# A change to a kernel

A Trainium2 kernel in raw Bass. Each change is traced through the code before it is run; then its result is given, and at the end why.

## The inputs

From the reference program:

~~~python
D_MODEL = 1024
BATCH = 1
SEQ = 512
DEPTH = 2
N_MIXERS = 2
EPS = 1e-6
POOL_WINDOWS = (2, 4, 8, 16)
N_POOL_GROUPS = len(POOL_WINDOWS)
POOL_GROUP_DIM = D_MODEL // N_POOL_GROUPS
HEAD_DIM = 64
N_HEADS = D_MODEL // HEAD_DIM
D_ATTN = N_HEADS * HEAD_DIM
ATTN_PATTERNS = ((128, 1), (512, 4), (2048, 16))
N_ATTN_GROUPS = len(ATTN_PATTERNS)
HEAD_GROUPS = tuple(N_HEADS // N_ATTN_GROUPS + (1 if g < N_HEADS % N_ATTN_GROUPS else 0) for g in range(N_ATTN_GROUPS))
ROPE_THETA = 10000.0
D_FF = -(-8 * D_MODEL // (3 * 256)) * 256
N_POOL_LAYERS = (DEPTH + 1) // 2
N_ATTN_LAYERS = DEPTH // 2
NEG_INF = -1e30
MIX_WIDTH = D_MODEL
SGU_CHUNK = 128
SGU_WIDTH = MIX_WIDTH // 2
SGU_GROUPS = 4
SGU_GROUP_DIM = SGU_WIDTH // SGU_GROUPS
ATT_WIDTH = MIX_WIDTH - SGU_WIDTH
ATT_HEAD_DIM = 64
ATT_HEADS = ATT_WIDTH // ATT_HEAD_DIM
IDX_HEADS = 4
IDX_HEAD_DIM = 64
TOPK_MAX = 256
ROPE_THETA_2 = 500000.0
ROPE_FRACTION = 4
D_FF_2 = 2816
Q_BLOCK = 128
RMS_EPS = 1e-6
def setup_inputs(seed=0):
    out = dict(first_inputs(seed))
    for name, value in second_inputs(seed + 1).items():
        if name != "x":
            out[name + "_2"] = value
    return out
def setup_inputs(seed=0):
    import zlib
    import numpy as np
    out = dict(_drawn_inputs(seed))
    spreads = {}
    factors = {'ada_b_2': 3.999,
     'norm_ffn1_2': 8.0,
     'norm_mix_2': 6.584,
     'sgu_b_2': 8.0,
     'norm_ffn2_2': 8.0,
     'final_norm_2': 2.73}
    for name, (base, spread) in spreads.items():
        noise = np.random.default_rng([zlib.crc32(name.encode()), seed]).standard_normal(out[name].shape)
        drawn = base * np.exp(spread * noise) if base else spread * noise
        out[name] = __import__('jax').numpy.asarray(drawn.astype(out[name].dtype))
    for name, factor in factors.items():
        out[name] = (out[name] * factor).astype(out[name].dtype)
    return out
~~~

## The kernel

This version passes the check below. Parts that the changes do not touch are left out, as marked.

~~~python
from contextlib import ExitStack
import numpy as np
import concourse.bass as bass
from concourse import mybir
P = 128
S = 512
D = 1024
KC = D // P
NB = S // P
DFF = 2816
NF = DFF // P
HD = 64
EPS = 1e-6
NEG = -1e30
TAKEN = -3e38
SLAB = 1024
# ... lines 17 to 23 stand in the diff
ACT = mybir.ActivationFunctionType
ALU = mybir.AluOpType
AX_X = mybir.AxisListType.X
POOL_WINDOWS = (2, 4, 8, 16)
HEAD_GROUPS = ((0, 6), (6, 11), (11, 16))
TOPK = 128
# ... lines 30 to 35 stand in the diff
for _name, _n in (("norm_mix", 16), ("norm_ffn", 16), ("norm_final", 8), ("pool_scale", 8), ("c", 8),
                  ("f1", 16), ("mix2", 16), ("f2", 16), ("final2", 8)):
    VEC_ROWS[_name] = _at
    _at += _n
N_VEC = _at
# ... lines 41 to 81 left out
def two_pi_parts():
    left, parts = 2.0 * np.pi, []
    for bits in (9, 9, 9):
        e = np.floor(np.log2(left))
        step = 2.0 ** (e - bits + 1)
# ... lines 87 to 91 left out
def program(nc, x, norm_mix, norm_ffn, norm_final, pool_w_in, pool_w_group, pool_scale, pool_w_out,
# ... lines 93 to 95 left out
    with ExitStack() as ctx:
# ... lines 97 to 106 left out
        xT = place("xT", [P, KC, S])
# ... lines 108 to 113 left out
        ada_w = place("ada_w", [P, 2, 4, 512])
        ada_acc = place("ada_acc", [P, 512])
# ... lines 116 to 123 left out
        work = place("work", [P, 4, S])
        vec = place("vec", [P, N_VEC])
        adab = place("adab", [P, 2 * N_MOD * KC])
        mod = place("mod", [P, 2 * N_MOD * KC])
# ... lines 128 to 133 left out
        ada_cols = place("ada_cols", [P, S // 32])
# ... lines 135 to 139 left out
        quarter_sum = squares[:, 1, :]
        ada_turned = place("ada_turned", [P, S // 32, 32], at=sq_at)
        rstd_all = sumsq
        act_lo = place("act_lo", [P, NF, S], FR, at=reg)
        act_hi = place("act_hi", [P, NF, S], FR, at=reg + NF * S * 4)
# ... lines 145 to 210 left out
        bank = [ctx.enter_context(nc.psum_tensor(f"bank{i}", [P, S], F32)) for i in range(8)]
# ... lines 212 to 216 left out
        s_xin = [sem(f"x_{half}_columns_loaded") for half in ("first", "last")]
# ... lines 218 to 220 left out
        s_lo = sem("slab_lo_ready")
        s_used = sem("slab_used_by_pe")
        s_x = sem("x_chunk_ready")
# ... lines 224 to 236 left out
        s_alo = sem("act_lo_ready")
        s_adaload = [sem(f"ada_half{h}_loaded") for h in range(2)]
        s_adastep = sem("ada_partial_sum")
        s_adaturn = sem("ada_sum_turned")
        s_adacols = sem("ada_sum_by_quarters")
        s_adamm = sem("ada_reduced")
        s_mod = sem("modulation_ready")
# ... lines 244 to 292 left out
        s_gate = sem("gate_scaled_by_rstd")
        s_up = sem("up_scaled_by_rstd")
        s_wide = sem("rstd_in_sbuf")
# ... lines 296 to 311 left out
        s_mul = sem("gate_times_up_ready")
# ... lines 313 to 315 left out
        def kview(w):
            return w.rearrange("(k p) c -> p k c", p=P)
# ... lines 318 to 331 left out
        N0, R0 = {}, {}
# ... lines 333 to 353 left out
        def order(f):
            return BLOCKED.index(f)
# ... lines 356 to 376 left out
        OUT_BANK = {"pool_out": 4, "out0": 0, "out1": 0, "out2": 0}
# ... lines 378 to 448 left out
        def _(sp):
            def load(r, src, i=0, shape=None, wait=True):
                if r >= RAW and wait:
                    last = r - RAW
                    f = next((f for f in BLOCKED if 4 <= last - R0[f"ffn{f}"] < 44), None)
                    if f is None:
                        sp.wait_ge(s_lo, slab_of(last) + 1 + 4 * i)
                    else:
                        blocks_free(f, (last - R0[f"ffn{f}"]) % 4, (last - R0[f"ffn{f}"]) // 4 - 1)
                dst = raw[:, r % RAW, :].rearrange("p (k c) -> p k c", c=shape)
                return sp.dma_start(dst, src).then_inc(s_load[r % RAW], 16)
            def blocks_free(f, x, b):
                if x in (0, 3):
                    sp.wait_ge(s_lo, N0[f"ffn{f}"] + 4 + (1 if x == 0 else 6) + 7 * b)
                else:
                    sp.wait_ge(s_t, 40 * order(f) + (3 if x == 1 else 4) + 4 * b)
# ... lines 465 to 471 left out
            def load_ffn(f):
                nb = R0[f"ffn{f}"]
                g, u = kview(gate_of[f]), kview(up_of[f])
                if f in BLOCKED:
# ... lines 476 to 481 left out
                    with sp.Fori(0, NF // 2 - 2) as i:
                        for x in range(4):
                            half = x // 2
                            blocks_free(f, x, i)
                            load(nb + 4 + x, (g, u)[x % 2][:, 4 * half:4 * half + 4, bass.ds(i * 256 + 512, 256)], shape=256, wait=False)
# ... lines 487 to 502 left out
            halves = pairs_of(pool_w_out[0], 0, 4)
            load_list("pool_out", [halves[j ^ 1] for j in range(8)], 256)
# ... lines 505 to 508 left out
            for layer in range(2):
# ... lines 510 to 513 left out
                for j, src in enumerate(pairs_of(w, OFF_IQ, 1)):
                    load(nb + j, src, shape=256)
                nk = nb + 2
                sp.wait_ge(s_lo, slab_of(nk - RAW) + 1)
                dst = raw[:, nk % RAW, :].rearrange("p (k c) -> p k c", c=P)
                ikw = kview(w)[:, :, OFF_IK:OFF_IK + HD]
                sp.dma_start(dst[:, :, 0:HD], ikw).then_inc(s_load[nk % RAW], 16)
                sp.dma_start(dst[:, :, HD:HD + IDX_HEADS], kview(w)[:, :, OFF_IW:OFF_IW + IDX_HEADS]).then_inc(s_ik2, 16)
                sp.dma_start(dst[:, :, HD + IDX_HEADS:P], ikw[:, :, IDX_HEADS:HD]).then_inc(s_ik2, 16)
# ... lines 523 to 525 left out
                for j, src in enumerate(rest):
# ... lines 527 to 530 left out
            for b in range(NB):
                sp.wait_ge(s_ynat, b + 1)
                sp.wait_ge(s_ynat2, b + 1)
                sp.dma_start(out[0, b * P:(b + 1) * P, :], y_nat[:, b, :]).then_inc(s_out[b], 16)
            for b in range(NB):
# ... lines 536 to 557 stand in the diff
                        pool.dma_start(a1["masks"][:, (2 + g) * P:(3 + g) * P], masks_c[g, :, 0:P]).then_inc(s_phaseld, 16)
                    return
                l = m - 1
                pool.dma_start(a2["causal"][:], masks_c[3]).then_inc(s_phaseld, 16)
                pool.dma_start(a2["masks"][:, 0, 0:P], masks_c[3, :, 0:P]).then_inc(s_phaseld, 16)
                pool.dma_start(a2["sguw"][:], sgu_w_2[l].rearrange("g t s -> t g s")).then_inc(s_phaseld, 16)
                pool.dma_start(a2["bbc"][:].rearrange("p g t -> p (g t)"),
# ... lines 565 to 573 stand in the diff
                for n in range(nb + POOL_LO[0], nb + POOL_LO[1]):
                    pool.wait_ge(s_hi, n + 1)
                    if n == nb + POOL_LO[0]:
                        pool.wait_ge(s_lo, n)
                    nc.gpsimd.tensor_tensor(w_lo[:, n % SPL, :], raw_slab(n), w_hi[:, n % SPL, :].bitcast(F32),
                                            ALU.subtract).then_inc(s_lo, 1)
            for l in range(2):
                pool.dma_start(brows[0:N_MOD * KC, l, :],
                               ada_b_2[l].rearrange("(k p) -> k p", p=P)).then_inc(s_vecs2, 16)
            for name, v in (("norm_final", norm_final), ("final2", final_norm_2)):
# ... lines 584 to 599 stand in the diff
            pool.wait_ge(s_alo, ACT0[5] + NF)
            pool.dma_start(final_gain, final_norm_2[None, :].to_broadcast([P, D])).then_inc(s_gain, 16)
        PHASE_LD = [64, 64 + 64, 64 + 128]
        @block.scalar
        def _(act):
# ... lines 605 to 609 left out
            def split_hi(nb, i=0):
# ... lines 611 to 614 left out
                for m in (1, 2):
                    if nb == N0[f"proj{m}"] + 2:
                        act.wait_ge(s_ik2, 32 * m)
                if nb >= SPL:
                    act.wait_ge(s_used, nb - SPL + 1 + 4 * i)
                nc.scalar.activation(w_hi[:, nb % SPL, :], raw_slab(nb), ACT.Copy).then_inc(s_hi, 1)
            def square_chunk(q, k):
                if q == 5:
                    total, part, size = work[:, 0, :], work[:, 1 + (k - 1) % 2, :], gain_col("norm_final", k)
                else:
                    act.wait_ge(s_x, 8 * q + k + 1)
                    total, part, size = sumsq[:], sq[:, (k - 1) % 2, :], 1.0
                if k == 0:
                    if q and q != 5:
                        act.wait_ge(s_sd, nth(q - 1))
                    if q == 5:
                        act.wait_ge(s_alo, ACT0[1] + NF)
                    nc.scalar.activation(total, xT[:, 0, :], ACT.Square, scale=size).then_inc(s_sq, 1)
                else:
                    if k >= 3:
                        act.wait_ge(s_sum, sum_count(q, k - 2))
                    nc.scalar.activation(part, xT[:, k, :], ACT.Square, scale=size).then_inc(s_sq, 1)
# ... lines 637 to 639 left out
            def gained_hi(q, k):
                act.wait_ge(s_x, 8 * q + k + 1)
                r = GAIN_ROW[q] + k
                nc.scalar.activation(h_hi[:, k, :], xT[:, k, :], ACT.Identity, scale=vec[:, r:r + 1]).then_inc(s_hhi, 1)
# ... lines 644 to 657 left out
            def norm_tail(q, hname, shift):
# ... lines 659 to 668 left out
                for k in range(KC):
# ... lines 670 to 673 left out
                    else:
                        if k == 0:
                            act.wait_ge(s_mod, 18 if shift < 72 else 36)
                        nc.scalar.activation(h_hi[:, k, :], src, ACT.Identity,
                                             bias=mod[:, shift + k:shift + k + 1]).then_inc(s_hhi, 1)
# ... lines 679 to 685 left out
            def act_his(f, kk):
                m = N0[f"ffn{f}"] + 4 + 63
                act.wait_ge(s_mul, 22 * order(f) + 2 * kk + 2)
                if kk < 3:
                    act.wait_ge(s_lo, m + (1, 4, 6)[kk] + 1)
                else:
                    for c in (2 * kk, 2 * kk + 1):
                        act.wait_ge(s_used, m + (1, 2, 4, 5)[(c - 6) // 4] + 1)
                for c in (2 * kk, 2 * kk + 1):
                    nc.scalar.activation(act_hi[:, c, :], act_f[:, c, :], ACT.Copy).then_inc(s_ahi, 1)
            def blocked_ffn(f):
# ... lines 697 to 699 left out
                def product_hi(p, j, i):
# ... lines 701 to 708 left out
                    if p == 0 and j < 3 and isinstance(i, int) and i == 0:
                        if j == 2:
                            act.wait_ge(s_used, n + 4)
# ... lines 712 to 714 left out
                def sum_hi(x):
# ... lines 716 to 719 left out
                    for k in range(4):
                        add = shift_sums[:, l, which, k:k + 1] if x == 0 else mod[:, shift + 4 + k:shift + 5 + k]
                        nc.scalar.activation(s_tile[:, x, 0, k, :], sum_f[:, x, k, :], ACT.Identity, bias=add).then_inc(s_shi, 1)
                def body(p, i, last=False):
                    m, e, muls = n + 4 + 7 * p, 30 * o + 3 * p, 22 * o + 2 * (p + 1)
                    one = bank[(1 + p) % 2]
                    act.wait_ge(s_used, m + 1 + 14 * i)
                    act.wait_ge(s_mul, muls - 1 + 4 * i)
                    nc.scalar.activation(work[:, 0, :], one[:], ACT.Copy).then_inc(s_evac, 1)
                    product_hi(p, 3, i)
                    if last:
                        act_his(f, 0)
                    act.wait_ge(s_used, m + 2 + 14 * i)
                    act.wait_ge(s_mul, muls + 4 * i)
                    nc.scalar.activation(work[:, 1, :], bank[2][:], ACT.Copy).then_inc(s_evac, 1)
                    product_hi(p, 4, i)
                    act.wait_ge(s_used, m + 3 + 14 * i)
                    nc.scalar.activation(work[:, 2, :], one[:], ACT.Copy).then_inc(s_evac, 1)
                    product_hi(p, 5, i)
                    product_hi(p, 6, i)
                    act.wait_ge(s_comb, e + 1 + 6 * i)
                    nc.scalar.activation(work[:, 0, :], work[:, 0, :], ACT.Silu).then_inc(s_sil, 1)
                    if last:
                        act_his(f, 1)
                        split_hi(n + 74)
                        act_his(f, 2)
                        split_hi(n + 75)
                    else:
                        product_hi(p + 1, 0, i)
                        product_hi(p + 1, 1, i)
                    act.wait_ge(s_used, m + 7 + 14 * i)
                    nc.scalar.activation(work[:, 3, :], one[:], ACT.Silu).then_inc(s_sil, 1)
                    if not last:
                        product_hi(p + 1, 2, i)
# ... lines 754 to 771 left out
            def ffn(f, q_next):
                nb, at, dt, aa = N0[f"ffn{f}"], AT0[f"ffn{f}"], DT0[f"ffn{f}"], ACT0[f]
                def body(i, first=False):
                    split_hi(nb + 2, i)
                    split_hi(nb + 3, i)
                    if first:
                        deviation(2 * f + 1)
                    for c in range(2):
                        if f < 2:
                            act.wait_ge(s_gate, NF * f + c + 1 + 2 * i)
                            nc.scalar.activation(work[:, c, :], work[:, c, :], ACT.Silu).then_inc(s_actT, 1)
                        else:
                            act.wait_ge(s_used, nb + 2 + 4 * i)
                            nc.scalar.activation(work[:, c, :], bank[c][:], ACT.Silu).then_inc(s_actT, 1)
                    split_hi(nb + 4, i)
                    split_hi(nb + 5, i)
                    for c in range(2):
                        act.wait_ge(s_dveT, dt + c + 1 + 2 * i)
                        nc.scalar.activation(act_hi[:, bass.ds(i * 2 + c, 1), :], work[:, 2 + c:3 + c, :], ACT.Copy).then_inc(s_ahi, 1)
# ... lines 791 to 833 left out
            def project(m, groups, bufs):
# ... lines 835 to 845 left out
                for g, (slabs, tiles) in enumerate(groups + [(0, [])]):
# ... lines 847 to 909 left out
                    for kind, idx in tiles:
# ... lines 911 to 919 left out
                        if kind in ROTATED:
                            if kind == "ik":
                                rows = slice(HD, HD + IDX_HEADS)
# ... lines 923 to 928 left out
            def mix(m):
                t = ATT[m]
                u0, b_, nu, nh = t["u0"], a2, t["nu"], t["nh"]
# ... lines 932 to 980 left out
            def dilated_attention():
# ... lines 982 to 993 left out
                def o_out(h):
                    act.wait_ge(s_pv, h + 1)
                    dst = b_["oT"][HD * (h % 2):HD * (h % 2) + HD, h // 2, :]
                    src = bank[4 + h % 2][0:HD, :]
                    if h >= DILATED:
                        dst, src = dst.rearrange("p (j r) -> p j r", r=4), src.rearrange("p (r j) -> p j r", r=4)
# ... lines 1000 to 1119 left out
        def _(dve):
# ... lines 1121 to 1145 left out
            def rstd_columns(q):
                inv = sd4[:, 1, :]
                if q == 5:
                    first = sd4[:, 3, :]
# ... lines 1150 to 1189 left out
            def act_los(f, kk):
                for c in (2 * kk, 2 * kk + 1):
                    dve.wait_ge(s_ahi, ACT0[f] + c + 1)
                    V.tensor_tensor(act_lo[:, c, :], act_f[:, c, :], act_hi[:, c, :].bitcast(F32), ALU.subtract).then_inc(s_alo, 1)
            def blocked_ffn(f):
# ... lines 1195 to 1218 left out
                def product_lo(p, j, i):
# ... lines 1220 to 1222 left out
                    V.tensor_tensor(lo, src, hi.bitcast(F32), ALU.subtract).then_inc(s_lo, 1)
                def sum_lo(x):
# ... lines 1225 to 1228 left out
                    for k in range(4):
                        dve.wait_ge(s_shi, 10 * o + 4 * x + k + 1)
                        add = shift_sums[:, l, which, k:k + 1] if x == 0 else mod[:, shift + 4 + k:shift + 5 + k]
                        V.scalar_tensor_tensor(out=s_tile[:, x, 1, k, :], in0=sum_f[:, x, k, :], scalar=add,
                                               in1=s_tile[:, x, 0, k, :].bitcast(F32), op0=ALU.add, op1=ALU.subtract).then_inc(s_slo, 1)
                def body(p, i, last=False):
                    m, e, b = n + 4 + 7 * p, 30 * o + 3 * p, p + 1
                    one = bank[(1 + p) % 2]
                    sil = 22 * o + 2 * b
                    def add(at, src, j, copied):
                        dve.wait_ge(s_evac, e + copied + 6 * i)
                        dve.wait_ge(s_used, m + j + 1 + 14 * i)
                        V.tensor_tensor(work[:, at, :], work[:, at, :], src[:], ALU.add).then_inc(s_comb, 1)
                    def times(at, other, half):
                        dve.wait_ge(s_sil, sil + half + 1 + 4 * i)
                        dve.wait_ge(s_comb, e + 3 + 6 * i)
                        V.tensor_tensor(act_f[:, bass.ds(i * 4 + 2 * b, 2), 256 * half:256 * half + 256],
                                        work[:, at, :].rearrange("p (c s) -> p c s", c=2),
                                        work[:, other, :].rearrange("p (c s) -> p c s", c=2), ALU.mult).then_inc(s_mul, 1)
                    product_lo(p, 3, i)
                    weight_sum(p, 6, i)
                    product_lo(p, 4, i)
                    if last:
                        act_los(f, 0)
                    product_lo(p, 5, i)
                    add(0, bank[3], 3, 1)
                    product_lo(p, 6, i)
                    add(1, one, 4, 2)
                    if last:
                        act_los(f, 1)
                        split_lo(n + 74)
                    else:
                        weight_sum(p + 1, 1, i)
                        product_lo(p + 1, 0, i)
                    add(2, bank[2], 5, 3)
                    times(0, 2, 0)
                    if last:
                        act_los(f, 2)
                        split_lo(n + 75)
                    else:
                        product_lo(p + 1, 1, i)
                        weight_sum(p + 1, 2, i)
                        product_lo(p + 1, 2, i)
                        weight_sum(p + 1, 4, i)
                    times(3, 1, 1)
# ... lines 1274 to 1276 left out
                V.tensor_tensor(sum_f[:, 0], block(0, 256), block(4, 256), ALU.add).then_inc(s_ssum, 1)
# ... lines 1278 to 1289 left out
                for c in range(2):
                    dve.wait_ge(s_sil, 22 * o + c + 1)
                    dve.wait_ge(s_used, n + 4)
                    V.tensor_tensor(act_f[:, c, :], work[:, c, :], bank[2 + c][:], ALU.mult).then_inc(s_mul, 1)
# ... lines 1294 to 1297 left out
                with dve.Fori(0, 4) as i:
                    body(0, i)
                    body(1, i)
                body(0, 4)
# ... lines 1302 to 1310 stand in the diff
                        if k:
                            dve.wait_ge(s_adastep, 8 * done + k + 8 * i)
                        w = ada_w[:, half, j, :]
                        if k == 0:
                            ins = V.tensor_scalar(ada_acc[:], w, cact[:, 0:1], None, ALU.mult)
                        else:
# ... lines 1317 to 1326 stand in the diff
                        dve.wait_ge(s_spread, 2 * f + 2)
                        V.tensor_copy(rstd_all[:], bank[6][:]).then_inc(s_wide, 1)
                        dve.wait_ge(s_wide, f + 1)
                    if f < 2:
                        for c in range(2):
# ... lines 1332 to 1343 stand in the diff
                    if f < 2:
                        for c in range(2):
                            dve.wait_ge(s_used, nb + 4 + 4 * i)
                            V.tensor_tensor(work[:, 2 + c, :], bank[2 + c][:], rstd_all[:], ALU.mult).then_inc(s_up, 1)
                    for c in range(2):
                        dve.wait_ge(s_actT, at + c + 1 + 2 * i)
                        if f < 2:
                            dve.wait_ge(s_up, NF * f + c + 1 + 2 * i)
                            V.tensor_tensor(work[:, 2 + c, :], work[:, 2 + c, :], work[:, c, :], ALU.mult).then_inc(s_dveT, 1)
# ... lines 1353 to 1392 stand in the diff
                    else:
                        dve.wait_ge(s_used, nb + 44 + 11 * (half + 1))
                for s in range(22):
                    if f in BLOCKED and s + 3 < NF // 2:
# ... lines 1397 to 1408 stand in the diff
                            gained_lo(q_next, s - 12)
                if q_next is None:
                    dve.wait_ge(s_gain, 16)
                    for b in range(NB):
# ... lines 1413 to 1427 left out
            def modulation_gains(l):
                m = 72 * l
                dve.wait_ge(s_mod, 18 * (l + 1))
                for n, (vecname, sc) in enumerate((("f1", 8), ("mix2", 32), ("f2", 56))):
                    r = VEC_ROWS[vecname] + 8 * l
                    ins = V.scalar_tensor_tensor(out=coefs[:, l, n, :], in0=mod[:, m + sc:m + sc + 8], scalar=1.0,
                                                 in1=vec[:, r:r + 8], op0=ALU.add, op1=ALU.mult)
                    if l == 0 and n == 0:
                        link(ins)
                        V.tensor_tensor(coefs[:, 0, 0, :], coefs[:, 0, 0, :], gain("norm_final"), ALU.mult)
                for n, s in enumerate((0, 48)):
                    V.tensor_tensor(shift_sums[:, l, n, :], mod[:, m + s:m + s + 4], mod[:, m + s + 4:m + s + 8], ALU.add)
                V.tensor_scalar(coefs[:, l, 3, :], mod[:, m + 16:m + 24], 0.5, None, ALU.mult)
                link(V.tensor_scalar(coefs[:, l, 4, :], mod[:, m + 64:m + 72], 0.5, None, ALU.mult))
            def out_phase(name, q_next, gate):
                nb, dt = N0[name], DT0[name]
                for j in range(4):
# ... lines 1445 to 1447 left out
                    for c in (2 * j, 2 * j + 1):
                        dve.wait_ge(s_used, nb + 2 * j + 2)
# ... lines 1450 to 1479 left out
            def project(m, groups, bufs):
# ... lines 1481 to 1484 left out
                def scaled_values(tiles, masks=0):
                    first = post[0]
                    post[0] += len(tiles)
                    for n, (_, idx) in enumerate(tiles):
                        dve.wait_ge(s_postmm, first + n + 1)
                        if idx >= 2:
                            dve.wait_ge(s_post, first + n - 1)
# ... lines 1492 to 1527 left out
                        link(V.tensor_tensor(bufs["turned"][:], aux[:], bufs["cos"][:, 1, :], ALU.mult))
                        V.tensor_tensor(rot, rot, bufs["turned"][:], ALU.add).then_inc(s_rot, 1)
# ... lines 1530 to 1555 left out
                staged, taken, rotated, first = [0], [0], [0], 0
# ... lines 1557 to 1634 left out
            def sgu(m, bufs, g):
                dve.wait_ge(s_sgumm, 4 * (m - 1) + g + 1)
                dve.wait_ge(s_actT, AT0[f"proj{m}"] + TILE_U + g + 1)
                dst = work[:, g, :]
# ... lines 1639 to 1657 left out
            def mix(m, gate):
                t = ATT[m]
                u0, bufs, nu, nh = t["u0"], a2, t["nu"], t["nh"]
# ... lines 1661 to 1749 left out
            def dilated_attention():
# ... lines 1751 to 1802 left out
                for g, (lo, hi) in enumerate(HEAD_GROUPS):
                    last = V.tensor_tensor(coef[:, :, lo:hi], coef[:, :, lo:hi],
# ... lines 1805 to 1852 left out
            def gain(name, l=0):
                r = VEC_ROWS[name] + 8 * l
                return vec[:, r:r + 8]
            def window(j, n):
# ... lines 1857 to 1860 left out
                for step in range(g + 1):
                    sh, dst = 2 ** step, winA[:, step % 2, :]
# ... lines 1863 to 1927 left out
        def _(pe):
            T = nc.tensor
# ... lines 1930 to 1939 left out
            def first_pair(nb, banks, mh, ml, hi_ready, lo_ready, between=None):
                def both(k, parts):
                    hi, lo = slab(nb + k // 4, 256)
                    for c in range(2):
                        at = slice(c * P, (c + 1) * P)
                        dst, wh, wl = bank[banks[c]][:], hi[:, k % 4, at], lo[:, k % 4, at]
# ... lines 1946 to 1952 left out
                for k in range(KC + 1):
                    if k < KC:
                        if k % 4 == 0:
                            pe.wait_ge(s_lo, nb + k // 4 + 1)
# ... lines 1957 to 1963 left out
            def half_pair(nb, half, banks, mh, ml, ready=None, i=0, midway=None):
                hi, lo = slab(nb + half, 256)
                pe.wait_ge(s_lo, nb + half + 1 + 4 * i)
                order = [(c, j) for c in range(2) for j in range(4)]
                if ready is not None:
                    order = [(c, j) for j in range(4) for c in range(2)]
# ... lines 1970 to 1977 left out
                ins.then_inc(s_used, 1)
# ... lines 1979 to 2009 left out
            def mean(q):
                pe.wait_ge(s_x, 8 * (4 if q == 5 else q) + 4)
# ... lines 2012 to 2017 left out
            def blocked_ffn(f, hname):
# ... lines 2019 to 2026 left out
                def product(p, j, i):
                    m, e, b = n + 4 + 7 * p + j, 30 * o + 3 * p, p + 1
                    one = bank[(1 + p) % 2]
                    dst = (one, bank[2], one, bank[3], one, bank[2], one)[j]
                    pe.wait_ge(s_lo, m + 1 + 14 * i)
                    if j == 0:
                        pe.wait_ge(s_sil, 22 * o + 2 * b - 1 + 4 * i)
                    elif j == 1:
                        pe.wait_ge(s_mul, 22 * o + 2 * b - 1 + 4 * i)
                    elif j == 3:
                        pe.wait_ge(s_mul, 22 * o + 2 * b + 4 * i)
                    elif j == 6:
# ... lines 2039 to 2041 left out
                    if isinstance(i, int) and i == 0 and p == 0 and j in (1, 2, 4, 5):
                        pe.wait_ge(s_slo, 10 * o + {1: 4, 2: 8, 4: 9, 5: 10}[j])
                    hi, lo = (t.rearrange("p (k c) -> p k c", c=256) for t in product_slab(f, j))
                    mh, ml = moving(j)
                    for c in range(2):
                        at = slice(c * P, (c + 1) * P)
                        out_c = dst[:, c * 256:(c + 1) * 256]
                        for k in range(4):
                            T.matmul(out_c, hi[:, k, at], mh[:, k, :], start=j in (0, 1, 3) and c == 0 and k == 0, stop=False,
                                     skip_group_check=True)
                            T.matmul(out_c, hi[:, k, at], ml[:, k, :], start=False, stop=False, skip_group_check=True)
                            ins = T.matmul(out_c, lo[:, k, at], mh[:, k, :], start=False, stop=k == 3, skip_group_check=True)
                    ins.then_inc(s_used, 1)
# ... lines 2055 to 2060 left out
                with pe.Fori(1, 4) as i:
                    for p in range(2):
                        for j in range(7):
                            product(p, j, i)
                for p in range(2):
                    for j in range(7):
# ... lines 2067 to 2074 stand in the diff
                    q = 2 * f + 1
                    if first and f < 2:
                        pe.wait_ge(s_x, 8 * q + 6)
                    if first:
                        first_pair(nb, (0, 1), h_hi, h_lo, H0[hname], H0[hname])
                    else:
                        pair(nb, (0, 1), h_hi, h_lo, None, i)
                    if not first:
                        pe.wait_ge(s_dveT, dt + 2 * i)
                    if first and f < 2:
                        square_sums(q)
                        half_pair(nb + 2, 0, (2, 3), h_hi, h_lo, None, i)
                        spread(q)
                        half_pair(nb + 2, 1, (2, 3), h_hi, h_lo, None, i)
# ... lines 2089 to 2126 stand in the diff
                            ins = mm3(dst, hi[:, j, c * P:(c + 1) * P],
                                      lo[:, j, c * P:(c + 1) * P], mh, ml, kk == 0 and j == 0, signal and j == 1)
                        if signal and c < 3:
# ... lines 2130 to 2139 stand in the diff
                            for c in range(4):
                                ins = T.transpose(bank[4 + b][:, c * P:(c + 1) * P], xT[:, c, b * P:(b + 1) * P], ident)
                            ins.then_inc(s_first, 1)
                    down(half, 9)
                    down(half, 10, signal=True)
            def out_phase(name, mh, ml, ready, free, between=None):
                nb, dt = N0[name], DT0[name]
                for s, v in free:
                    pe.wait_ge(s, v)
                for j in range(4):
                    if j >= 2:
                        pe.wait_ge(s_x, free_x[name] + 2 * (j - 1))
                    first = OUT_BANK[name] + 2 * (j % 2)
                    if j == 0 and between is not None:
                        first_pair(nb, (first, first + 1), mh, ml, H0["attn0"], H0["attn0"], between)
                    else:
                        pair(nb + 2 * j, (first, first + 1), mh, ml, ready if j == 0 else None)
            free_x = {"pool_out": 8, "out0": 24, "out1": 56, "out2": 80}
            def project(m, groups, bufs, hname):
                nb, at = N0[f"proj{m}"], AT0[f"proj{m}"]
# ... lines 2160 to 2163 left out
                counts, turned = [], []
                def posts(tiles):
                    for kind, idx, tile in tiles:
# ... lines 2167 to 2174 left out
                        elif j >= 2:
# ... lines 2176 to 2200 left out
                for g, (slabs, tiles) in enumerate(groups):
                    if g >= 2:
                        pe.wait_ge(s_actT, at + counts[g - 2])
                        pe.wait_ge(s_dveT2, RO0[m] + turned[g - 2])
                    if m and g == 0:
                        first_pair(n, (0, 1), h_hi, h_lo, H0[hname], H0[hname])
                    elif slabs == 2:
                        for half in range(2):
                            if m == 0 and g < 2 and half == 0:
                                pe.wait_ge(s_x, 8 * 2 + 6 + 2 * g)
# ... lines 2211 to 2219 left out
                    else:
                        hi, lo = slab(n, P)
                        pe.wait_ge(s_lo, n + 1)
# ... lines 2223 to 2225 left out
                        ins.then_inc(s_used, 1)
# ... lines 2227 to 2237 left out
                    if m and g == 2:
                        pe.wait_ge(s_iwT, m)
                        rows = slice(HD, HD + IDX_HEADS)
# ... lines 2241 to 2299 left out
            def mix(m):
                t = ATT[m]
                u0, bufs, nu, nh = t["u0"], a2, t["nu"], t["nh"]
# ... lines 2303 to 2383 left out
            def dilated_attention():
                nh, bufs, n_steps = 16, a1, len(A0)
                pe.wait_ge(s_actT, AT0["out0"])
                def values(h):
# ... lines 2388 to 2398 left out
                    for k in (0, 2, 1, 3):
                        v = slice(k * P + HD * (h % 2), k * P + HD * (h % 2) + HD)
                        if h < DILATED:
                            dst, pt, fresh = slice(k * P, min(k + 2, NB) * P), slice(2 * k * P, min(2 * k + 2, 7) * P), k == 0
                        else:
                            dst, pt, fresh = slice(k * P, (k + 1) * P), slice(k * P, (k + 1) * P), True
# ... lines 2405 to 2540 left out
~~~

## The check

Each version is built for the chip and then run in the instruction-level simulator with its race detector on. The run must end, and the outputs must be finite and agree with the reference within bounds. A version can fail by a data race, a semaphore race, a deadlock, NaN or inf, wrong values, a read of memory that it has not written, or a refusal by the build. The simulator fills memory that was never written with NaN and refuses most reads of bytes that still belong to an earlier tile.

## Change 1, to the kernel above

~~~diff
--- before.py
+++ after.py
@@ -17,7 +17,7 @@
 RAW = 4
 SPL = 2
 POOL_LO = (10, 23)
-BLOCKED = (4, 5)
+BLOCKED = (2, 3, 4, 5)
 F32 = mybir.dt.float32
 FR = mybir.dt.float32r
 I32 = mybir.dt.int32
@@ -30,6 +30,9 @@
 SGU_GROUPS = 4
 IDX_HEADS = 4
 N_MOD = 9
+ADA_GATE_UP = {0: 0, 1: 15}
+ADA_DOWN = {0: range(10, 15), 1: range(25, 30), 2: range(30, 32), 3: range(32, 36)}
+ADA_UNITS = 2 * N_MOD
 OFF_U, OFF_VA, OFF_Q, OFF_K, OFF_V, OFF_IQ, OFF_IK, OFF_IW = 0, 512, 1024, 1536, 2048, 2560, 2816, 2880
 VEC_ROWS = {}
 _at = 0
@@ -536,22 +539,21 @@
                 sp.wait_ge(s_out[b], 16)
         @block.gpsimd
         def _(pool):
-            def ada_loads(f):
-                w = kview(ada_w_2[f // 2])
-                def halves(i, first=False):
+            def ada_loads(u0, u1):
+                def halves(u, i=0):
+                    w = kview(ada_w_2[u // ADA_UNITS])
                     for half in range(2):
-                        if not first:
-                            pool.wait_ge(s_adastep, 8 * (N_MOD * f - 1) + 4 * half + 4 + 8 * i)
-                        pool.dma_start(ada_w[:, half], w[:, 4 * half:4 * half + 4, bass.ds(i * 512 + (f % 2) * N_MOD * 512, 512)])\
+                        if u:
+                            pool.wait_ge(s_adastep, 8 * (u - 1) + 4 * half + 4 + 8 * i)
+                        pool.dma_start(ada_w[:, half], w[:, 4 * half:4 * half + 4, bass.ds(i * 512 + u % ADA_UNITS * 512, 512)])\
                             .then_inc(s_adaload[half], 16)
-                if f == 0:
-                    halves(0, True)
-                with pool.Fori(1 if f == 0 else 0, N_MOD) as i:
-                    halves(i)
+                halves(u0)
+                with pool.Fori(0, u1 - u0 - 1) as i:
+                    halves(u0 + 1, i)
             def mix_tables(m):
                 pool.wait_ge(s_used, N0[f"proj{m}"])
                 if m == 0:
-                    pool.wait_ge(s_adastep, 8 * N_MOD)
+                    pool.wait_ge(s_adastep, 8 * ADA_GATE_UP[1])
                     pool.dma_start(a1["cos"][:], rope_c.rearrange("p (n s) -> p n s", s=S)).then_inc(s_phaseld, 16)
                     pool.dma_start(a1["masks"][:, 0:3 * P], masks_c[0, :, 0:3 * P]).then_inc(s_phaseld, 16)
                     for g in (1, 2):
@@ -565,9 +567,9 @@
                                sgu_b_2[l].rearrange("g t -> (g t)")[None, :].to_broadcast([P, 4 * P]))\
                     .then_inc(s_phaseld, 16)
             def positions(m):
-                pool.wait_ge(s_adastep, 8 * N_MOD * (m + 2))
-                if 2 * m in BLOCKED:
-                    pool.wait_ge(s_used, N0[f"ffn{2 * m}"] + 74)
+                pool.wait_ge(s_used, N0[f"ffn{2 * m}"] + 74)
+                if m == 1:
+                    pool.wait_ge(s_adastep, 8 * ADA_DOWN[3][0])
                 pool.dma_start(side["ang"][:, 3, :].bitcast(I32), positions_2[0:1, :].to_broadcast([P, S])).then_inc(s_pos, 16)
             def project_lo(m):
                 nb = N0[f"proj{m}"]
@@ -584,16 +586,19 @@
                 r = VEC_ROWS[name]
                 pool.dma_start(vrows[r:r + KC, :], v.rearrange("(k p) -> k p", p=P)).then_inc(s_vecs2, 16)
             pool.wait_ge(s_win, 8)
-            ada_loads(0)
+            ada_loads(0, ADA_GATE_UP[1])
             mix_tables(0)
             pool.wait_ge(s_pv, ATT[1]["p0"])
-            ada_loads(1)
-            ada_loads(2)
+            ada_loads(ADA_GATE_UP[1], ADA_UNITS)
+            ada_loads(ADA_UNITS, ADA_DOWN[2][0])
+            pool.wait_ge(s_used, N0["ffn2"] + 74)
+            ada_loads(ADA_DOWN[2][0], ADA_DOWN[3][0])
             positions(1)
             mix_tables(1)
             project_lo(1)
             pool.wait_ge(s_pv, ATT[2]["p0"])
-            ada_loads(3)
+            pool.wait_ge(s_used, N0["ffn3"] + 74)
+            ada_loads(ADA_DOWN[3][0], 2 * ADA_UNITS)
             positions(2)
             mix_tables(2)
             project_lo(2)
@@ -1302,9 +1307,7 @@
                 body(1, 4, True)
             def ffn(f, q_next, gate):
                 nb, at, dt, aa = N0[f"ffn{f}"], AT0[f"ffn{f}"], DT0[f"ffn{f}"], ACT0[f]
-                late = 1 if f < 2 else 0
-                done = N_MOD * f - late
-                def ada_half(i, half):
+                def ada_half(done, half, i=0):
                     dve.wait_ge(s_adaload[half], 16 * (done + 1) + 16 * i)
                     for j in range(4):
                         k = 4 * half + j
@@ -1317,10 +1320,37 @@
                             ins = V.scalar_tensor_tensor(out=ada_acc[:], in0=w, scalar=cact[:, k:k + 1], in1=ada_acc[:],
                                                          op0=ALU.mult, op1=ALU.add)
                         ins.then_inc(s_adastep, 1)
+                def ada_sum(done, turned, i=0):
+                    dve.wait_ge(s_adastep, 8 * done + 8 + 8 * i)
+                    V.transpose(turned, ada_acc[:]).then_inc(s_adaturn, 1)
+                    dve.wait_ge(s_adaturn, done + 1 + i)
+                    V.tensor_reduce(ada_cols[:], turned.rearrange("p (b r) -> p b r", r=32), AX_X, ALU.add).then_inc(s_adacols, 1)
+                def ada_out(done, src, i=0):
+                    dve.wait_ge(s_adamm, done + 1 + i)
+                    for r in range(4):
+                        rows = slice(32 * r, 32 * r + 32)
+                        ins = V.tensor_tensor(mod[rows, bass.ds(i * 4 + 4 * done, 4)],
+                                              src[rows, 0:S // 32].rearrange("p (j r) -> p r j", r=4)[:, r, :],
+                                              adab[rows, bass.ds(i * 4 + 4 * done, 4)], ALU.add)
+                    ins.then_inc(s_mod, 1)
+                def ada_in_down(s):
+                    for n, u in enumerate(ADA_DOWN.get(f, ())):
+                        first = (1, 5, 9, 12, 16)[n] if len(ADA_DOWN[f]) > 4 else (1, 5, 12, 16)[n]
+                        half = int(first >= 9)
+                        if s == first + (3 if first == 9 else 4):
+                            ada_out(u, bank[4 if half else 0])
+                    for n, u in enumerate(ADA_DOWN.get(f, ())):
+                        first = (1, 5, 9, 12, 16)[n] if len(ADA_DOWN[f]) > 4 else (1, 5, 12, 16)[n]
+                        if s == first:
+                            ada_half(u, 0)
+                        if s == first + 1:
+                            ada_half(u, 1)
+                            ada_sum(u, work[:, 3, :])
                 def body(i, ada, first=False):
+                    done = ADA_GATE_UP.get(f, 0) - 1
                     split_lo(nb + 2, i)
                     if ada:
-                        ada_half(i, 0)
+                        ada_half(done, 0, i)
                     split_lo(nb + 3, i)
                     if first:
                         rstd_columns(2 * f + 1)
@@ -1332,12 +1362,8 @@
                             dve.wait_ge(s_used, nb + 2 + 4 * i)
                             V.tensor_tensor(work[:, c, :], bank[c][:], rstd_all[:], ALU.mult).then_inc(s_gate, 1)
                     if ada:
-                        ada_half(i, 1)
-                    if ada:
-                        dve.wait_ge(s_adastep, 8 * done + 8 + 8 * i)
-                        V.transpose(ada_turned[:].rearrange("p b r -> p (b r)"), ada_acc[:]).then_inc(s_adaturn, 1)
-                        dve.wait_ge(s_adaturn, done + 1 + i)
-                        V.tensor_reduce(ada_cols[:], ada_turned[:], AX_X, ALU.add).then_inc(s_adacols, 1)
+                        ada_half(done, 1, i)
+                        ada_sum(done, ada_turned[:].rearrange("p b r -> p (b r)"), i)
                     split_lo(nb + 4, i)
                     split_lo(nb + 5, i)
                     dve.wait_ge(s_alo, aa + 2 * i)
@@ -1353,40 +1379,21 @@
                         else:
                             dve.wait_ge(s_used, nb + 4 + 4 * i)
                             V.tensor_tensor(work[:, 2 + c, :], work[:, c, :], bank[2 + c][:], ALU.mult).then_inc(s_dveT, 1)
+                    if ada:
+                        ada_out(done, bank[7], i)
                     for c in range(2):
                         dve.wait_ge(s_ahi, aa + c + 1 + 2 * i)
                         V.tensor_tensor(act_lo[:, bass.ds(i * 2 + c, 1), :], work[:, 2 + c:3 + c, :],
                                         act_hi[:, bass.ds(i * 2 + c, 1), :].bitcast(F32), ALU.subtract).then_inc(s_alo, 1)
-                    if ada:
-                        dve.wait_ge(s_adamm, done + 1 + i)
-                        for r in range(4):
-                            rows = slice(32 * r, 32 * r + 32)
-                            ins = V.tensor_tensor(mod[rows, bass.ds(i * 4 + 4 * done, 4)],
-                                                  bank[5][rows, 0:S // 32].rearrange("p (j r) -> p r j", r=4)[:, r, :],
-                                                  adab[rows, bass.ds(i * 4 + 4 * done, 4)], ALU.add)
-                        ins.then_inc(s_mod, 1)
-                if f < 4:
-                    if f < 2:
-                        body(0, False, True)
-                    with dve.Fori(late, N_MOD + late) as i:
-                        body(i, True)
-                    with dve.Fori(N_MOD + late, NF // 2) as i:
-                        body(i, False)
-                elif f in BLOCKED:
+                if f in BLOCKED:
                     blocked_ffn(f)
                     nb += 30
                 else:
-                    with dve.Fori(0, NF // 2) as i:
-                        body(i, False)
+                    body(0, False, True)
+                    with dve.Fori(1, NF // 2) as i:
+                        body(i, True)
                 if f == 1:
                     modulation_gains(0)
-                if f == 2:
-                    dve.wait_ge(s_wide, 3)
-                    for k in range(KC):
-                        V.scalar_tensor_tensor(out=xT[:, k, :], in0=xT[:, k, :], scalar=gain("norm_final")[:, k:k + 1],
-                                               in1=rstd_all[:], op0=ALU.mult, op1=ALU.mult).then_inc(s_x, 1)
-                if f == 3:
-                    modulation_gains(1)
                 def down_done(half, c):
                     if c < 3:
                         dve.wait_ge(s_down, 6 * f + 3 * half + c + 1)
@@ -1397,12 +1404,20 @@
                         act_los(f, s + 3)
                     if s < 21:
                         split_lo(nb + 44 + s + 2)
+                    if f == 2 and 7 <= s < 11:
+                        dve.wait_ge(s_wide, 3)
+                        for k in (2 * s - 14, 2 * s - 13):
+                            V.scalar_tensor_tensor(out=xT[:, k, :], in0=xT[:, k, :], scalar=gain("norm_final")[:, k:k + 1],
+                                                   in1=rstd_all[:], op0=ALU.mult, op1=ALU.mult).then_inc(s_x, 1)
                     if f in (2, 4) and 15 <= s < 20:
                         rope_tables(f // 2, s - 15)
                     if 11 <= s < 15:
                         c = s - 11
                         down_done(0, c)
                         residual(c, bank[4 + c][:], gate)
+                    ada_in_down(s)
+                    if f == 3 and s == 20:
+                        modulation_gains(1)
                     if 12 <= s < 16 and q_next is not None:
                         add_square(q_next, s - 12)
                         if q_next in SCALED_AFTER:
@@ -2067,8 +2082,12 @@
                         product(p, j, 4)
             def ffn(f, hname):
                 nb, at, dt, aa = N0[f"ffn{f}"], AT0[f"ffn{f}"], DT0[f"ffn{f}"], ACT0[f]
-                late = 1 if f < 2 else 0
-                done = N_MOD * f - late
+                done = ADA_GATE_UP.get(f, 0) - 1
+                def ada_matmul(u, dst, i=0):
+                    pe.wait_ge(s_adacols, u + 1 + i)
+                    if u > 0 or not isinstance(i, int):
+                        pe.wait_ge(s_mod, u + i)
+                    T.matmul(dst[:, 0:S // 32], quarter_sum[:], ada_cols[:], start=True, stop=True).then_inc(s_adamm, 1)
                 def body(i, ada, first=False):
                     if not first:
                         pe.wait_ge(s_actT, at + 2 * i)
@@ -2089,38 +2108,31 @@
                     else:
                         pair(nb + 2, (2, 3), h_hi, h_lo, None, i)
                     if ada:
-                        pe.wait_ge(s_adacols, done + 1 + i)
-                        if f or not isinstance(i, int):
-                            pe.wait_ge(s_mod, done + i)
-                        T.matmul(bank[5][:, 0:S // 32], quarter_sum[:], ada_cols[:], start=True, stop=True).then_inc(s_adamm, 1)
+                        if isinstance(i, int):
+                            ada_matmul(done + i, bank[7])
+                        else:
+                            ada_matmul(done, bank[7], i)
                 if f in BLOCKED:
                     blocked_ffn(f, hname)
                     nb += 30
                 else:
-                    body(0, 1 < f < 4, True)
-                if f == 0:
+                    body(0, False, True)
                     body(1, True)
-                if f in BLOCKED:
-                    pass
-                elif f < 4:
-                    with pe.Fori(2 if f == 0 else 1, N_MOD + late) as i:
+                    with pe.Fori(2, NF // 2) as i:
                         body(i, True)
-                    with pe.Fori(N_MOD + late, NF // 2) as i:
-                        body(i, False)
-                else:
-                    with pe.Fori(1, NF // 2) as i:
-                        body(i, False)
-                def down(half, kk, i=0, loop=False, signal=False):
+                def down(half, kk, i=0, loop=False, signal=False, step=2):
                     n = nb + 44 + 11 * half + kk
                     hi, lo = slab(n, 512)
-                    pe.wait_ge(s_lo, n + 1 + 2 * i)
+                    pe.wait_ge(s_lo, n + 1 + step * i)
                     if half == 0:
-                        pe.wait_ge(s_alo, aa + 2 * kk + 2 + 4 * i)
+                        pe.wait_ge(s_alo, aa + 2 * kk + 2 + 2 * step * i)
                     for c in range(4):
+                        if f < 2 and half == 0 and kk == 0 and c == 3:
+                            pe.wait_ge(s_mod, ADA_DOWN[f][0])
                         for j in range(2):
                             k = 2 * kk + j
                             if loop:
-                                mh, ml = act_hi[:, bass.ds(i * 4 + k, 1), :], act_lo[:, bass.ds(i * 4 + k, 1), :]
+                                mh, ml = act_hi[:, bass.ds(i * 2 * step + k, 1), :], act_lo[:, bass.ds(i * 2 * step + k, 1), :]
                             else:
                                 mh, ml = act_hi[:, k:k + 1, :], act_lo[:, k:k + 1, :]
                             dst = bank[(4 if half == 0 else 0) + c][:].rearrange("p (o s) -> p o s", o=1)
@@ -2130,10 +2142,28 @@
                             ins.then_inc(s_down, 1)
                     ins.then_inc(s_used, 1)
                 for half in range(2):
+                    units = list(ADA_DOWN.get(f, ()))
+                    if half and len(units) > 2:
+                        pe.wait_ge(s_mod, units[1] + 1)
                     down(half, 0)
-                    with pe.Fori(0, 4) as i:
-                        down(half, 1, i, True)
-                        down(half, 2, i, True)
+                    if half and len(units) > 2:
+                        pe.wait_ge(s_x, 8 * (2, 4, 6, 8)[f] + 1)
+                        if len(units) > 4:
+                            ada_matmul(units[2], bank[4])
+                    if half == 0 and units:
+                        if f in BLOCKED:
+                            pe.wait_ge(s_mul, 22 * order(f) + 22)
+                        else:
+                            pe.wait_ge(s_gate, NF * (f + 1))
+                    if units[2 * half:]:
+                        with pe.Fori(0, 2) as i:
+                            for kk in range(1, 5):
+                                down(half, kk, i, True, step=4)
+                            ada_matmul(units[-2 * half], bank[4 * half], i)
+                    else:
+                        with pe.Fori(0, 4) as i:
+                            down(half, 1, i, True)
+                            down(half, 2, i, True)
                     if f == 5 and half == 1:
                         pe.wait_ge(s_x, 8 * 11 + 4)
                         for b in range(NB):
~~~

### Trace

1. Hunks in order.
 - BLOCKED becomes (2, 3, 4, 5); `order(f)` now gives 0..3 for ffn2..ffn5.
 - ADA tables: ADA_GATE_UP {0: 0, 1: 15}; ADA_DOWN 10..14, 25..29, 30..31, 32..35; ADA_UNITS 18.
 - Pool: `ada_loads(u0, u1)` fills `ada_w`, raises `s_adaload`, waits `s_adastep`; `mix_tables` and `positions` get new thresholds; the call order changes, with two `s_used` waits.
 - DVE: `ada_half`, `ada_sum`, `ada_out`, `ada_in_down`. Among the buffers are `ada_acc`, `ada_cols`, `work[:, 3, :]`, `mod`, banks 7, 0 and 4.
 - DVE `body`: `ada_out` moves before `act_lo`, bank 5 becomes bank 7. Final-norm scaling of `xT` and `modulation_gains(1)` move into the down steps.
 - PE: `ada_matmul`, `down` with `step`, new waits on `s_mod`, `s_x`, `s_gate` and `s_mul`.

2. Are the 36 units covered once? For f=0, done=-1 and `Fori(1, 11)` gives done+i = 0..9. Down has 10..14. For f=1, done=14 gives 15..24, then 25..29. ffn2 has 30, 31 and ffn3 has 32..35. Pool loads 0..14, 15..17, 18..29, 30..31, 32..35. In `ada_loads(15, 18)` the loop is u=16 with i=0,1; in `ada_loads(30, 32)` it is u=31 with i=0. No loop crosses a layer: 18 starts its own call. Each load after unit 0 waits `8 * (u - 1) + 4 * half + 4`, which is the previous unit's use of that half. The counts agree.

3. Is `ada_cols` overwritten while PE reads it? `ada_out(u)` waits `s_adamm` u+1 before the next unit's `ada_sum`. In the down steps with firsts (1,5,9,12,16), outs fall at 5, 9, 12, 16, 20, and the out loop runs before the start loop in `ada_in_down`. Each reduce follows the previous matmul. `ada_acc` is rewritten only after the `s_adaturn` wait. Closed by those waits.

4. `work[:, 3, :]` as the turned sum: for f<2 its last ACT reader is the `act_hi` copy, and DVE waits `s_ahi` before `act_lo`. In a blocked ffn, ACT writes it in the last Silu, and DVE's `times(3, 1, 1)` waits `s_sil` before step 1. The q==5 squares use `work` 0, 1 and 2. Closed on these lines.

5. Bank 7 in gate-up: a second matmul waits `s_mod` u; for f=0, unit 0 skips it because nothing precedes. Down half 0 overwrites bank 7 at c=3 and has `pe.wait_ge(s_mod, ADA_DOWN[f][0])`, 10 or 25, which covers units 9 and 24. That closes it. Statistics banks are partly in lines left out.

6. Bank 0 when unit one of the down phase is written. For f<2 PE waits `s_gate` 22(f+1), the last gate read of banks 0 and 1. For blocked ffns it waits `s_mul` 22·order+22; per ffn the count is 2 plus ten bodies of 2, so 22. The last p=1 body has one = bank[0], read by the final Silu, then `times` waits `s_sil`. Writing bank 0 is safe.

7. Deadlock in half 0, f=0? PE loop i=0 takes kk 1..4, then `ada_matmul(10)` needs `s_adacols` 11, raised by DVE at s=2. DVE at s=5 first calls `split_lo` for slab 7; if slot reuse needs slab 5 used, PE reaches it after the matmul, which needs only s=2. At i=1 the matmul needs `s_adacols` 12 (s=6) and `s_mod` 11 (s=5). No cycle.

8. Half 1, f=0: before `down(1, 0)` PE waits `s_mod` 12, so unit 11 has left bank 0. After it PE waits `s_x` 17: bank 4's residual chunk 0 has been read, at s=11. Unit 12 goes to bank 4 and is read at s=12; 13 after kk=4 (out at s=16); 14 after kk=8 (out at s=20). For f=1 the thresholds are 27 and 33; for f=3, 34 and 65. These work.

9. f=2 differs: `units` is [30, 31], so `len(units) > 2` is false. Is half 0 still used? `units[2 * half:]` with half 0 is nonempty, so the loop issues `ada_matmul(30, bank[0], i)` for units 30 and 31. DVE reads with `bank[4 if half else 0]`: firsts 1 and 5 give half=0, bank 0, at s=5 and s=9. Then half 1 begins with `down(1, 0)`, whose c=0 target is `bank[(4 if half == 0 else 0) + c]`, bank 0, with start set. What makes it wait for DVE's read of unit 31?
 - `if half and len(units) > 2: pe.wait_ge(s_mod, units[1] + 1)` is skipped.
 - `s_alo` is waited only when half == 0.
 - `pe.wait_ge(s_lo, n + 1 + step * i)` with n = nb+55 remains.
 That slab is split on DVE by `split_lo(nb + 44 + s + 2)` at s=9. In the same trip the order is: `split_lo`, the two `xT` scalings for s=9, then `ada_in_down(9)` with `ada_out(31, bank[0])`. So the increment PE waits for is raised before the read. PE's earlier waits, slab 10 at s=8 and the last `s_alo` at s=7, are earlier still. `s_mod` was last waited at 31, for unit 31's matmul, which covers unit 30 only.

10. Could another edge close it? `split_lo` at s=9 may wait for slab 9's use, but that holds DVE for PE, not the reverse. PE still has kk=10 to run, about 24 matmuls of 512 columns, so DVE may well finish first in time; that is timing, not a semaphore. Both touch bank 0: DVE reads columns 0..15 over all partitions, PE writes all 512. The Trainium skill on PSUM states that TensorE writing while VectorE reads one bank and quadrant is a collision, with no arbitration, and must be guarded by semaphore. The two accesses are unordered.

11. Remaining places. The `xT` scaling at f=2, s=7..10 adds eight `s_x` before the residual at s=11, so residual numbering from 48 is kept. `modulation_gains(1)` at f=3, s=20 comes after `ada_out(35)`. `positions(1)` waits 256 steps, through unit 31, reached at s=6, before rope tables at s=15. Whether blocked buffers overlay `quarter_sum` or `sumsq` stands in lines left out.

12. The counts and the f=0, 1 and 3 guards hold, and no deadlock was found. The one fault on the printed lines is at ffn2: bank 0 is restarted by `down(1, 0)` with no order after `ada_out(31)`. It needs no particular schedule to be unordered, so the race detector should report it; values may still be right by timing.

Verdict before the run: it fails with a data race (chance of passing: 14 in 100).

### Result

The version failed with a data race.

~~~text
PsumBankConflict: PSUM bank conflict (core 0): PE WRITE(bank4) and the earlier DVE READ(bank4) both use PSUM bank 4, partitions 0-31, and nothing orders them: the earlier instruction is DVE instruction #1241 and engine PE is only synchronized with DVE instructions through #1239.
Prior Instruction I-6516 : DVE TensorTensor wait:S[ada_reduced]>=30 out=[dt.float32@mod_66_set+116:[[144, 32], [1, 4]]] in=[dt.float32@bank4_set:[[512, 32], [4, 4]], dt.float32@adab_65_set+116:[[144, 32], [1, 4]]] op=AluOpType.add 
Current Instruction I-14093 :  PE Matmult wait:S[x_chunk_ready]>=36 out=[dt.float32@bank4_set:[[512, 128], [1, 256]]] in=[dt.float32r@turn_hi_59_set:[[256, 128], [1, 256]], dt.float32r@ones_r_60_set:[[128, 128], [1, 128]]] start_tensor_calc=True stop_tensor_calc=True tile_size=(128, 128) tile_position=(0, 0) 
~~~

## Trying a fix

The DVE read waits `ada_reduced` 30 and writes `mod` from column 116 = 4·29: it is `ada_out(29, bank[4])`, with `first` 16, in trip 16 + 4 = 20 of ffn1. The PE matmul waits `x_chunk_ready` 36, likely the `mean` after the down phase. Count 36 covers only the residual of trip 14. `down(1, 10)` waits for the split of trip 19, likely DVE #1239; the split of trip 20 and the read #1241 follow. The `+ 4` of `ada_in_down` set this off, for units 14 and 35 too. Trace step 9 has the same slip on bank 0: unit 31 is read after trip 9's split. Each read must precede the last split that PE waits for; moving it needs no new PE wait and so no new cycle: trips 18 and 8.

~~~diff
--- before.py
+++ after.py
@@ -1338,5 +1338,5 @@
                         first = (1, 5, 9, 12, 16)[n] if len(ADA_DOWN[f]) > 4 else (1, 5, 12, 16)[n]
                         half = int(first >= 9)
-                        if s == first + (3 if first == 9 else 4):
+                        if s == min(first + 3, 18):
                             ada_out(u, bank[4 if half else 0])
                     for n, u in enumerate(ADA_DOWN.get(f, ())):
~~~

Reads now fall in trips 4, 8, 12, 15 and 18, each after its sum. The matmul of unit 29 needs the split and sum of trip 17, so waiting in trip 18 closes no cycle; trip 19's split then carries the read to PE before `down(1, 10)`. Trip 9's split does so for unit 31. Counts stay the same. The main risk is a hidden fault in ffn2 or ffn3, now blocked, in overlays on left-out lines. Chance of passing: 62 in 100.

The patched version passed the check.

The run confirms that moving the reads cures the fault; the patched version was not run on a chip. "Each read must precede the last split that PE waits for" is too strong, since a PE wait on `s_mod` also orders it. "and so no new cycle" does not follow, because an earlier DVE wait can close one. The bank 0 part was not tested alone. Trip 19's split being #1239 and the writer being `mean` were guesses at left-out lines. That units 14 and 35 had the same fault is not shown: the message names unit 29 alone, and the next writes to bank 4 after ffn0 and ffn3 stand in left-out lines.

## Why change 1 failed

The rule comes from the message and from the Trainium skill on PSUM: a TensorE write and a VectorE read of one bank and quadrant must be separated by a semaphore, whichever columns they touch. On a chip an overlap raises an error and can give wrong data; whether these two overlap is not run.

Before the change every ADA result was read in a gate-up body. Later bodies' `split_lo` stood behind that read on DVE, and PE waited for those splits before the down phase wrote the bank. A unit in the down phase has that cover only if a split that PE still waits for follows its read.

The trace in hindsight. The verdict was right, but from another pair than the one reported. Steps 9 and 10 found ffn2's unguarded restart of bank 0 after `ada_out(31)`; the patched version reads unit 31 one trip earlier and lacks that gap, though no run names it.

Step 8 is incomplete: its thresholds hold for the writes they guard, but it places unit 14's read at s=20 and never asks what PE next does to bank 4. Step 12 is false in "the f=0, 1 and 3 guards hold", since f=1 is the reported case.

Step 12's "The one fault on the printed lines is at ffn2" misses ffn1. Step 5 left the statistics banks partly to unprinted lines; the write that hit is likely `mean`, among them.

To carry over. When a PSUM bank is lent to a side computation inside a phase, follow its last read past the end of that phase and find the semaphore that orders the next writer of the bank after it, for every length of the unit list.
